# A change to a kernel

A Trainium2 kernel in raw Bass. Each change is traced through the code before it is run; then its result is given, and at the end why.

## The inputs

From the reference program:

~~~python
D_MODEL = 1024
BATCH = 1
SEQ = 512
DEPTH = 1
DEC_BATCH = 8
DEC_SEQ = 16
PAST_LEN = 512
CHUNK = 64
N_PREV_CHUNKS = 8
BAND = (N_PREV_CHUNKS + 1) * CHUNK
SSM_WIDTH = D_MODEL // 2
SSM_GROUP = 16
SSM_GROUPS = SSM_WIDTH // SSM_GROUP
SSM_STATE = 64
ATT_WIDTH = D_MODEL - SSM_WIDTH
ATT_HEAD_DIM = 64
ATT_HEADS = ATT_WIDTH // ATT_HEAD_DIM
REL_CLIP = 128
N_MEM = 256
MEM_HEADS = 4
MEM_HEAD_DIM = D_MODEL // MEM_HEADS
N_GROUPS = 4
EXPERTS_PER_GROUP = 8
N_EXPERTS = N_GROUPS * EXPERTS_PER_GROUP
TOP_K = 2
D_FF_EXPERT = D_MODEL // 4
EPS = 1e-6
F32 = jnp.float32
NEG_INF = -1e30
kernel_name = 'hymba_s5_chunkband_hmoe_stream_step'
~~~

The reference program's inputs, by name, type and shape:

~~~text
x_prompt: float32 [1, 512, 1024]
x_sample: float32 [8, 16, 1024]
mem_prompt: float32 [1, 256, 1024]
cache_attn_k: float32 [1, 8, 512, 8, 64]
cache_attn_v: float32 [1, 8, 512, 8, 64]
state_ssm_re: float32 [1, 8, 32, 64]
state_ssm_im: float32 [1, 8, 32, 64]
cache_mem_k: float32 [1, 8, 256, 4, 256]
cache_mem_v: float32 [1, 8, 256, 4, 256]
norm_mix: float32 [1, 1024]
w_in: float32 [1, 1024, 2048]
ssm_lambda_re: float32 [1, 32, 64]
ssm_lambda_im: float32 [1, 32, 64]
ssm_log_step: float32 [1, 32]
ssm_b_re: float32 [1, 32, 64, 16]
ssm_b_im: float32 [1, 32, 64, 16]
ssm_c_re: float32 [1, 32, 16, 64]
ssm_c_im: float32 [1, 32, 16, 64]
ssm_d: float32 [1, 512]
w_glu: float32 [1, 512, 1024]
att_q_gain: float32 [1, 64]
att_k_gain: float32 [1, 64]
att_rel_bias: float32 [1, 8, 257]
out_norm_ssm: float32 [1, 512]
out_norm_att: float32 [1, 512]
w_out: float32 [1, 1024, 1024]
norm_mem: float32 [1, 1024]
mem_in_norm: float32 [1, 1024]
w_mem_q: float32 [1, 1024, 1024]
w_mem_k: float32 [1, 1024, 1024]
w_mem_v: float32 [1, 1024, 1024]
w_mem_o: float32 [1, 1024, 1024]
mem_q_gain: float32 [1, 256]
mem_k_gain: float32 [1, 256]
norm_ffn: float32 [1, 1024]
router_g_w: float32 [1, 1024, 4]
router_g_b: float32 [1, 4]
router_e_w: float32 [1, 4, 1024, 8]
router_e_b: float32 [1, 4, 8]
exp_w_gate: float32 [1, 32, 1024, 256]
exp_w_up: float32 [1, 32, 1024, 256]
exp_w_down: float32 [1, 32, 256, 1024]
~~~

## The kernel

This version passes the check below. Parts that the changes do not touch are left out, as marked.

~~~python
from contextlib import ExitStack
import numpy as np
import concourse.bass as bass
from concourse import mybir
F32 = mybir.dt.float32
U32 = mybir.dt.uint32
I32 = mybir.dt.int32
ALU = mybir.AluOpType
ACT = mybir.ActivationFunctionType
AXX = mybir.AxisListType.X
P = 128
D = 1024
KT = D // P
TP, TS = 512, 128
NT = (TP + TS) // P
T = NT * P
NB, SQ = 8, 16
# ... lines 18 to 22 left out
G, GC, GS = 32, 16, 64
GP = G // 2
L = 8
NCH = T // L
PCH = TP // L
HALVES = 2
HP = GP // HALVES
# ... lines 30 to 56 left out
    for hf in range(HALVES):
# ... lines 58 to 136 left out
    before = W_LOADS[:W_LOADS.index(u) + 1]
# ... lines 138 to 143 left out
R = CONST + 2560
WORDS = R + 25472
def program(nc, x_t, x_rows, mem_t, mem_rows, dense_w, exp_gu, exp_dn, ck_t, cv, cmk_t, cmv, cols, k_gain, mk_gain,
# ... lines 147 to 149 left out
    with ctx:
        arena = ctx.enter_context(nc.sbuf_tensor("arena", [P, WORDS], F32))
# ... lines 152 to 160 left out
        def at(off, *dims, p0=0, p1=P):
            n = int(np.prod(dims))
            v = arena[p0:p1, off:off + n]
            if len(dims) == 1:
                return v
            names = "abcd"[:len(dims)]
            s = " ".join(names)
            return v.rearrange(f"p ({s}) -> p {s}", **{k: d for k, d in zip(names, dims)})
# ... lines 169 to 216 left out
        y_half = [at(R + 2 * T * i, 2 * T) for i in range(2)]
# ... lines 218 to 221 left out
        Gm = at(R + 4608, HP, 2, P)
        UT = at(R + 6656, G, NCH)
        BL = [at(R + 9216 + 1024 * i, HP, L, GC) for i in range(2)]
        Kt = at(R + 9216, HP, 2, P)
        Wm = [at(R + 11264 + 1152 * i, HP, L + 1, GC) for i in range(2)]
        Kpad = [at(R + 13568 + 1024 * i, 4, 256, p1=GC) for i in range(2)]
        tA = R + 15616
        t1, t2 = (lambda *d: at(tA, *d)), (lambda *d: at(tA + 1152, *d))
        Vr, Vi = at(tA, HP, NCH), at(tA + 640, HP, NCH)
        Sr, Si = at(tA + 1280, HP, NCH), at(tA + 1920, HP, NCH)
        Tr, Ti = at(R + 18176, HP, PCH), at(R + 18688, HP, PCH)
        rho_t = at(R + 19200, HP, PCH)
        wr, wi = at(R + 19712, HP, PCH), at(R + 20224, HP, PCH)
# ... lines 235 to 248 left out
        fin = small(2, GP, NB + 1)
# ... lines 250 to 303 left out
        dve_chain, act_chain, pool_chain = sem("dve_chain"), sem("act_chain"), sem("pool_chain")
        w_landed = [sem(f"w_landed{i}") for i in range(3)]
        names = ("xT_landed xT_rest_landed w0_half_landed x_landed consts_landed ssm_landed rel_landed consts_built x_squared rstd_x_ready hT_ready "
                 "qk_stats qk_factor qk_normed k_stored0 k_stored1 v_stored u_stored0 u_stored1 U_landed U_turned b_ready w_ready "
                 "kpad_ready kt_landed0 kt_landed1 state_ready gelu_sq gelu_arg gelu_th gelu_ready "
# ... lines 309 to 315 left out
        S = {n: sem(n) for n in names}
# ... lines 317 to 327 left out
        chosen, before = rt(NT + 1, NE), rt(NT + 1, NE)
# ... lines 329 to 476 left out
        def _(sp):
# ... lines 478 to 512 left out
            for i in range(8):
# ... lines 514 to 523 left out
                for j in range(L):
                    sp.dma_start(Kt[GC * j:GC * j + GC, 4 * q:4 * q + 4, i % 2, :],
                                 Kpad[i % 2][:, :, P - GC * j:2 * P - GC * j]).then_inc(S[f"kt_landed{i % 2}"], 16)
# ... lines 527 to 529 left out
            sp.wait_ge(S["kt_landed0"], 16 * 32)
            sp.wait_ge(S["kt_landed1"], 16 * 32)
# ... lines 532 to 603 left out
        def _(pe):
# ... lines 605 to 664 left out
            for hf in range(HALVES):
# ... lines 666 to 674 left out
                for i in range(4):
                    ps = claim(pe, ("K", 4 * hf + i)).rearrange("p (a b) -> p a b", a=4)
                    lo = GS * (i % 2)
                    for a in range(4):
                        pr = 4 * (i // 2) + a
                        for r in range(2):
                            last = nc.tensor.matmul(ps[0:GC, a, :], Bb[r][lo:lo + GS, HP * hf + pr, :],
# ... lines 682 to 686 left out
                for i in range(4):
                    ps = claim(pe, ("V", 4 * hf + i))
                    r = i % 2
                    for a in range(4):
                        pr = 4 * (i // 2) + a
                        for g2 in range(2):
                            last = nc.tensor.matmul(ps[GS * g2:GS * g2 + GS, a * NCH:(a + 1) * NCH],
                                                    Gm[:, pr, r, GS * g2:GS * g2 + GS],
                                                    UT[:, 2 * (HP * hf + pr) + g2, :], start=True, stop=True)
                    last.then_inc(product_ready, 1)
                fill(FILL[hf][1])
                pe.wait_ge(S["state_ready"], hf + 1)
                for i in range(4):
# ... lines 700 to 703 left out
                    for a in range(4):
                        pr = 4 * (i // 2) + a
                        nc.tensor.matmul(ps[0:NCH, a, :], UT[:, 2 * (HP * hf + pr) + g2, :], Kt[:, pr, g2, :],
# ... lines 707 to 931 left out
        def _(act):
            n_chain = [0]
            def link(ins):
                n_chain[0] += 1
                ins.then_inc(act_chain, 1)
                act.wait_ge(act_chain, n_chain[0])
# ... lines 938 to 999 left out
            def gelu_square(hf):
                act.wait_ge(drained["YT"], 4 * hf + 4)
                A(gelu_sq[hf], y_half[hf], ACT.Square).then_inc(S["gelu_sq"], 1)
# ... lines 1003 to 1005 left out
            for hf in range(HALVES):
# ... lines 1007 to 1018 left out
                if hf:
                    act.wait_ge(S["state_ready"], 2)
# ... lines 1021 to 1194 left out
        def _(pool):
            n_chain = [0]
            g = nc.gpsimd
            def link(ins):
                n_chain[0] += 1
                ins.then_inc(pool_chain, 1)
                pool.wait_ge(pool_chain, n_chain[0])
# ... lines 1202 to 1239 left out
            pool.wait_ge(S["state_ready"], 2)
            g.dma_start(s_out, fin).then_inc(S["s_stored"], 16)
# ... lines 1242 to 1301 left out
        def _(dve):
            n_chain = [0]
            v = nc.vector
            def link(ins):
                n_chain[0] += 1
                ins.then_inc(dve_chain, 1)
                dve.wait_ge(dve_chain, n_chain[0])
# ... lines 1309 to 1350 left out
            full = [P, GP, GC]
            Fr, Fi = (spread(sm[i].unsqueeze(2), full) for i in (9, 10))
            dve.wait_ge(S["x_squared"], NT)
            cmul(Bb[0], Bb[1], Fr, Fi, bc[:, 0], bc[:, 1], t1(GP, GC), t2(GP, GC))
            for lo, n in ((1, 1), (1, 2), (1, 4)):
                m = {1: 1, 2: 2, 4: 4}[n]
                pr_, pi_ = (spread(Pw[r][:, :, m:m + 1], [P, GP, n]) for r in range(2))
                cmul(Pw[0][:, :, m + 1:m + 1 + n], Pw[1][:, :, m + 1:m + 1 + n], Pw[0][:, :, 1:1 + n], Pw[1][:, :, 1:1 + n],
                     pr_, pi_, t1(GP, n), t2(GP, n))
            for r in range(2):
                for j in range(L):
                    ins = v.tensor_copy(Pv[r][:, :, j], Pw[r][:, :, L - 1 - j])
                link(ins)
            cur = (cosp, sinp)
            for a, b in ((7, 8), (9, 10), (7, 8)):
                cmul(sm[a], sm[b], cur[0], cur[1], cur[0], cur[1], sm[11], sm[12])
                cur = (sm[a], sm[b])
            e8 = cur
            dve.wait_ge(S["rel_landed"], 16)
            link(v.tensor_copy(rel_ext[0:NH, 0:P], spread(rel_ext[0:NH, P:P + 1], [NH, P])))
            link(v.tensor_copy(bias_far[0:NH, :], rel_ext[0:NH, 0:1]))
            v.tensor_scalar(rel_ext[0:NH, :], rel_ext[0:NH, :], bias_far[0:NH, :], None, ALU.subtract).then_inc(S["rel_built"], 1)
            def half_matrices(hf):
                s = slice(HP * hf, HP * hf + HP)
                sh = [P, HP, L, GC]
                br_, bi_ = (spread(Bb[r][:, s, :].unsqueeze(2), sh) for r in range(2))
                pr_, pi_ = (spread(Pv[r][:, s, :].unsqueeze(3), sh) for r in range(2))
                if hf:
                    done(dve, ("Y", 3))
                x, y = t1(HP, L, GC), t2(HP, L, GC)
                v.tensor_tensor(x, br_, pr_, ALU.mult)
                tt(y, bi_, pi_, ALU.mult)
                tt(BL[0], x, y, ALU.subtract)
                v.tensor_tensor(x, br_, pi_, ALU.mult)
                tt(y, bi_, pr_, ALU.mult)
                v.tensor_tensor(BL[1], x, y, ALU.add).then_inc(S["b_ready"], 1)
                dve.wait_ge(S["b_ready"], hf + 1)
            def half_outputs(hf):
                s = slice(HP * hf, HP * hf + HP)
                sh = [P, HP, L + 1, GC]
                cr_, ci_ = (spread(bc[:, 2 + r, s, :].unsqueeze(2), sh) for r in range(2))
                pr_, pi_ = (spread(Pw[r][:, s, :].unsqueeze(3), sh) for r in range(2))
                x, y = t1(HP, L + 1, GC), t2(HP, L + 1, GC)
                v.tensor_tensor(x, cr_, pr_, ALU.mult)
                tt(y, ci_, pi_, ALU.mult)
                tt(Wm[0], x, y, ALU.subtract)
                v.tensor_tensor(x, cr_, pi_, ALU.mult)
                tt(y, ci_, pr_, ALU.mult)
                xf, yf, wf = (a.rearrange("p a b c -> p (a b c)") for a in (x, y, Wm[1]))
                v.scalar_tensor_tensor(wf, xf, -1.0, yf, ALU.mult, ALU.subtract).then_inc(S["w_ready"], 1)
                dve.wait_ge(S["w_ready"], hf + 1)
            def phases(hf):
                s = slice(HP * hf, HP * hf + HP)
                x, y = wr, wi
                v.tensor_copy(Tr[:, :, 0], e8[0][:, s])
                link(v.tensor_copy(Ti[:, :, 0], e8[1][:, s]))
                n = 1
                while n < PCH:
                    a_, b_ = (spread(q[:, :, n - 1:n], [P, HP, n]) for q in (Tr, Ti))
                    cmul(Tr[:, :, n:2 * n], Ti[:, :, n:2 * n], Tr[:, :, 0:n], Ti[:, :, 0:n], a_, b_, x[:, :, 0:n], y[:, :, 0:n])
                    n *= 2
                link(v.tensor_copy(rho_t, spread(sm[6][:, s].unsqueeze(2), [P, HP, PCH])))
                link(v.memset(rho_t[:, :, 0], 0.0))
            def kernels(hf):
                for i in range(4):
                    key = ("K", 4 * hf + i)
                    done(dve, key)
                    kp = Kpad[i % 2]
                    if 4 * hf + i >= 2:
                        dve.wait_ge(S[f"kt_landed{i % 2}"], 16 * 8 * (2 * hf + i // 2))
                    ps = bank(key).rearrange("p (a b) -> p a b", a=4)
                    v.tensor_copy(kp[:, :, P:2 * P], ps[0:GC]).then_inc(drained["K"], 1)
                    dve.wait_ge(drained["K"], 4 * hf + i + 1)
                    gs = HP * hf + 4 * (i // 2)
                    dd = d_tmp[0:GC].rearrange("p (a c) -> p a c", c=GC)
                    dg = dskip.rearrange("p (a g) -> p a g", g=2)[:, gs:gs + 4, i % 2]
                    tt(dd, spread(ident[0:GC, 0:GC].unsqueeze(1), [GC, 4, GC]), spread(dg.unsqueeze(2), [GC, 4, GC]), ALU.mult)
                    v.tensor_tensor(kp[:, :, P:P + GC], kp[:, :, P:P + GC], dd, ALU.add).then_inc(S["kpad_ready"], 1)
            def states(hf):
                s = slice(HP * hf, HP * hf + HP)
# ... lines 1431 to 1440 stand in the diff
                link(v.tensor_tensor_scan(flat(wi), flat(rho_t), flat(zz), 0.0, ALU.mult, ALU.add))
                v.tensor_tensor(z, wr, Tr, ALU.mult)
                tt(zz, wi, Ti, ALU.mult)
                if hf:
                    done(dve, ("Y", 3))
                v.tensor_tensor(Sr[:, :, 1:PCH], z[:, :, 0:PCH - 1], zz[:, :, 0:PCH - 1], ALU.subtract)
                tt(fin[:, 0, s, 0:1], z[:, :, PCH - 1:PCH], zz[:, :, PCH - 1:PCH], ALU.subtract)
                v.tensor_tensor(z, wr, Ti, ALU.mult)
                tt(zz, wi, Tr, ALU.mult)
                v.tensor_tensor(Si[:, :, 1:PCH], z[:, :, 0:PCH - 1], zz[:, :, 0:PCH - 1], ALU.add)
                tt(fin[:, 1, s, 0:1], z[:, :, PCH - 1:PCH], zz[:, :, PCH - 1:PCH], ALU.add)
                v.memset(Sr[:, :, 0:1], 0.0)
                v.memset(Si[:, :, 0:1], 0.0)
                SS = [q[:, :, PCH:NCH].rearrange("p a (b c) -> p a b c", c=2) for q in (Sr, Si)]
                VV = [q[:, :, PCH:NCH].rearrange("p a (b c) -> p a b c", c=2) for q in (Vr, Vi)]
                sh = [P, HP, NB]
                ar_, ai_ = (spread(Pw[r][:, s, L:L + 1], sh) for r in range(2))
                x, y = wr[:, :, 0:NB], wi[:, :, 0:NB]
                zr, zi = z[:, :, 0:NB], zz[:, :, 0:NB]
                v.tensor_copy(SS[0][:, :, :, 0], s0[:, 0, s, :])
                v.tensor_copy(SS[1][:, :, :, 0], s0[:, 1, s, :])
                cmul(zr, zi, s0[:, 0, s, :], s0[:, 1, s, :], ar_, ai_, x, y)
                v.tensor_tensor(SS[0][:, :, :, 1], zr, VV[0][:, :, :, 0], ALU.add)
                tt(SS[1][:, :, :, 1], zi, VV[1][:, :, :, 0], ALU.add)
                cmul(zr, zi, SS[0][:, :, :, 1], SS[1][:, :, :, 1], ar_, ai_, x, y)
                v.tensor_tensor(fin[:, 0, s, 1:NB + 1], zr, VV[0][:, :, :, 1], ALU.add)
                link(v.tensor_tensor(fin[:, 1, s, 1:NB + 1], zi, VV[1][:, :, :, 1], ALU.add))
                link(v.memset(Kpad[0][:, :, 0:P], 0.0))
                v.memset(Kpad[1][:, :, 0:P], 0.0).then_inc(S["state_ready"], 1)
                dve.wait_ge(S["state_ready"], hf + 1)
            def norm_rows(src, dst, ss_ap, f_ap, heads, hd, stats, factor, count, gain, signal, n):
                sh = [P, heads, hd]
                s3 = src.rearrange("p (h d) -> p h d", h=heads)
                d3 = dst.rearrange("p (h d) -> p h d", h=heads)
                tt(dst, src, src, ALU.mult)
                v.tensor_reduce(ss_ap, d3, AXX, ALU.add).then_inc(stats, 1)
                dve.wait_ge(factor, count)
                fb = spread(f_ap.unsqueeze(2), sh)
                if gain is None:
                    v.tensor_tensor(d3, s3, fb, ALU.mult).then_inc(signal, 1)
                else:
                    tt(d3, s3, fb, ALU.mult)
                    v.tensor_tensor(d3, d3, spread(gain.unsqueeze(1), sh), ALU.mult).then_inc(signal, 1)
            dve.wait_ge(S["consts_built"], 1)
            half_matrices(0)
            dve.wait_ge(S["consts_landed"], 16 * 4)
            for i in range(10):
                dve.wait_ge(drained["qk"], i + 1)
                if i >= 2:
                    done(dve, ("qkT", i - 2))
                if i >= 7:
                    dve.wait_ge(S[f"k_stored{i % 2}"], 16 * ((i - 5) // 2))
                norm_rows(raw[i % 2], nrm[i % 2], qss[:, i % 4, :], qf[:, i % 4, :], NH, HD, S["qk_stats"], S["qk_factor"],
                          i + 1, kg if i >= 5 else None, S["qk_normed"], i)
            dve.wait_ge(S["mem_squared"], 2)
            link(v.memset(Kpad[0][:, :, 0:P], 0.0))
            link(v.memset(Kpad[1][:, :, 0:P], 0.0))
            half_outputs(0)
            phases(0)
            dve.wait_ge(S["memT_landed"], 16)
            for k in range(KT):
                ins = v.tensor_scalar(memT[:, k, :], memT[:, k, :], mem_in_norm[:, k:k + 1], None, ALU.mult)
            ins.then_inc(S["memT_ready"], 1)
            dve.wait_ge(S["bias_landed"], 16 * NH)
            link(v.memset(bias_new, NEG))
            v.tensor_copy(bias_new[:, 112:128], bias_s[:, 128:144]).then_inc(S["bias_built"], 1)
            kernels(0)
            states(0)
            phases(1)
            half_matrices(1)
            half_outputs(1)
            kernels(1)
            states(1)
            dve.wait_ge(S["state_ready"], 2)
            for hf in range(2):
                dve.wait_ge(S["gelu_sq"], hf + 1)
                link(v.tensor_scalar(gelu_sq[hf], gelu_sq[hf], 0.044715, 1.0, ALU.mult, ALU.add))
                v.tensor_tensor(gelu_sq[hf], gelu_sq[hf], y_half[hf], ALU.mult).then_inc(S["gelu_arg"], 1)
                dve.wait_ge(S["gelu_th"], hf + 1)
                v.scalar_tensor_tensor(y_half[hf], gelu_sq[hf], 1.0, y_half[hf], ALU.add, ALU.mult).then_inc(S["gelu_ready"], 1)
            done(dve, ("Y", 7))
            for i in range(2):
                dve.wait_ge(S[f"kt_landed{i}"], 16 * 32)
            link(v.memset(qblk, 0.0))
            for a in range(NPAIR):
                for h2 in range(2):
                    lo = HD * h2
                    c0 = (2 * a + h2) * SQ
                    ins = v.tensor_copy(qblk[lo:lo + HD, :, a, c0:c0 + SQ],
                                        qT[lo:lo + HD, a, TP:T].rearrange("p (b s) -> p b s", s=SQ))
            ins.then_inc(S["qblk_ready"], 1)
            dve.wait_ge(S["bias_p_landed"], 16)
            link(v.memset(bias_p[0:CH, :, P + CH:2 * P], NEG))
            for c in range(4):
                dve.wait_ge(drained["gg"], c + 1)
                done(dve, ("gv", c))
                v.scalar_tensor_tensor(ysT[:, c, 0:TP], glu_t[c % 2], 1.0, bank(("gv", c)), ALU.add, ALU.mult).then_inc(drained["gv"], 1)
            def soft_in(i, parts, signal):
                for j, (key, n, b, c0) in enumerate(parts):
                    done(dve, key)
                    ps = bank(key)
                    if b is not None:
                        w = b.shape[-1]
                        link(v.tensor_tensor(ps[:, c0:c0 + w], ps[:, c0:c0 + w], b, ALU.add))
                    if i >= 4 and j == 0 and not mem[0]:
                        dve.wait_ge(S["p_scaled"], i - 3)
                    link(v.tensor_reduce(smax[:, i % 4, j:j + 1], ps[:, 0:n], AXX, ALU.max))
                src = smax[:, i % 4, 0:1]
                if len(parts) == 2:
                    tt(smax[:, i % 4, 0:1], smax[:, i % 4, 0:1], smax[:, i % 4, 1:2], ALU.max)
                v.tensor_scalar(smax[:, i % 4, 2:3], src, -1.0, None, ALU.mult).then_inc(signal, 1)
            def soft_out(i, kinds, two, signal):
# ... lines 1553 to 1974 left out
~~~

## The check

Each version is built for the chip and then run in the instruction-level simulator with its race detector on. The run must end, and the outputs must be finite and agree with the reference within bounds. A version can fail by a data race, a semaphore race, a deadlock, NaN or inf, wrong values, a read of memory that it has not written, or a refusal by the build. The simulator fills memory that was never written with NaN and refuses most reads of bytes that still belong to an earlier tile.

## Change 1, to the kernel above

~~~diff
--- before.py
+++ after.py
@@ -1431,10 +1431,8 @@
                 dve.wait_ge(drained["V"], 4 * hf + 4)
                 vp = [q[:, :, 0:PCH] for q in (Vr, Vi)]
                 x, y = wr, wi
-                z = at(R + 13568, HP, PCH)
-                zz = at(R + 14080, HP, PCH)
-                dve.wait_ge(S["kt_landed0"], 16 * 8 * 2 * (hf + 1))
-                dve.wait_ge(S["kt_landed1"], 16 * 8 * 2 * (hf + 1))
+                z, zz = y_half[1][:, 0:HP * PCH], y_half[1][:, HP * PCH:2 * HP * PCH]
+                z, zz = (q.rearrange("p (a b) -> p a b", a=HP) for q in (z, zz))
                 cmul(z, zz, vp[0], vp[1], Tr, Ti, x, y, conj_b=True)
                 flat = lambda q: q.rearrange("p a b -> p (a b)")
                 v.tensor_tensor_scan(flat(wr), flat(rho_t), flat(z), 0.0, ALU.mult, ALU.add)
~~~

### Trace

1. The diff has one hunk, in `states(hf)` on the Vector queue.
 - It moves `z` and `zz` from R+13568 and R+14080 to slices of `y_half[1]`.
 - It reshapes both to `p a b` with a=8.
 - It deletes the waits on `kt_landed0` and `kt_landed1` for 256·(hf+1).
 - The buffers touched are `Kpad`, `Kt` and `y_half[1]`; the semaphores are the two `kt_landed` ones.

2. Sizes of the new views. HP = 8 and PCH = 64, so each is 512 words. `y_half[1]` spans R+1280 to R+2560. `z` is R+1280..1792 and `zz` is R+1792..2304, inside it. The reshape gives [128, 8, 64], as before, so `z[:, :, 0:NB]`, `flat(z)` and the scan see the same shapes. The operands are fp32 in SBUF starting at partition 0, legal for the Vector engine.

3. Who else holds R+1280..2304? `Gm` starts at R+4608, `UT` at R+6656, `wr` and `wi` at R+19712 and above, so none overlap. `y_half[0]` ends at R+1280, so the first half's results stay clear. Some writers of `y_half[1]` are in lines not printed, but `gelu_square(1)` waits for `drained["YT"]` of 8. The half-1 Y products follow `pe.wait_ge(S["state_ready"], hf + 1)`, which the Vector engine raises after its last use of `z`. Other tenants of this range, if any, are in omitted lines. Nothing printed conflicts.

4. Is `z` written before it is read? `cmul(z, zz, vp[0], vp[1], Tr, Ti, x, y, conj_b=True)` fills all 512 words of each before the scans, and later multiplications rewrite them in full. There is no unwritten read here.

5. What did the removed waits protect? The obvious use was `z` over `Kpad[0]` (R+13568..14592), and that overlap is gone. A second access to `Kpad` remains in `states`: `link(v.memset(Kpad[0][:, :, 0:P], 0.0))`, then `v.memset(Kpad[1][:, :, 0:P], 0.0)`. Their readers are the SP copies of `Kpad[i % 2][:, :, P - GC * j:2 * P - GC * j]`. For j=0 the columns are 128..256. For j=1 they are 112..240, and for j=7 they are 16..144. Seven of eight copies read columns inside 0:P, which the memset writes.

6. Which waits order those copies before the memset at hf=0?
 - `kernels(0)`, i=0 and 1: no kt wait.
 - i=2: `kt_landed0` ≥ 16·8·1 = 128, covering the copies of i=0.
 - i=3: `kt_landed1` ≥ 128, covering i=1.
 - The copies of i=2 and i=3 start only after `kpad_ready` from those trips. They bring the counts to 256 each.
 
 The deleted lines waited for exactly 256. Now nothing printed on the Vector queue waits for them before the memset.

7. Could another wait cover them transitively? `drained["V"]` ≥ 4 comes from products reading `Gm` and `UT`; the printed V loop has no dependency on `Kt` or `Kpad`. The lines between the K and V loops are left out, so a kt wait there cannot be excluded, though V needs none. The Vector chain semaphore orders only Vector instructions. The Trainium skill's DMA page says the full completion increment is the ordering a kernel author has, and that increment is not awaited here.

8. The same question at hf=1. The i=4 trip waits 256 on `kt_landed0`, i=5 waits 256 on `kt_landed1`, and i=6 and 7 wait 384. The copies of i=6 and 7 reach 512, formerly awaited by 256·2. `done(dve, ("Y", 3))` concerns first-half outputs and does not cover them. The final 16·32 waits come after `states(1)`, too late. The memsets write zeros over zeros, so values survive, but the accesses still conflict.

9. Does `Kt` suffer as well? The Tensor queue waits for `state_ready` and then multiplies by `Kt[:, pr, g2, :]`. Formerly `state_ready` implied every `Kt` copy of the half had landed. Now it does not. Lines 700 to 703 are left out and could hold a kt wait, so this second race is likely but not certain. If it happens, stale or partial `Kt` could also spoil values. The `Kpad` race stands regardless of those lines.

10. Deadlock: only waits were removed and all increments remain, so no cycle is added.

11. Weighing. The new buffer appears sound. The removed waits also ordered the `Kpad` memsets after the SP reads of trips 2 and 3, and probably the `Kt` writes before the Tensor reads. The forecast is a data race, first in `states(0)`, between a `Kpad` memset and outstanding copies, or on `Kt` right after. The remaining doubt is an unseen wait on the path to `drained["V"]`.

Verdict before the run: it fails with a data race (chance of passing: 10 in 100).

### Result

The version failed with a data race.

~~~text
RaceCondition: Single-core race (core 0)
WRITE(arena) without proper synchronization with prior op READ(arena) that updates kt_landed0 to 160, but this WRITE only waited on kt_landed0 >= 128. The prior op is SDMA packets on HWDGE queue of SP (qSPDynamicHW) engines 0,1,2,3,4,5,6,7,8,9,10,11,12,13,14,15 (#47 on engine 0).
Prior Instruction I-110 :  SP DMACopy out=[dt.float32@arena_set+887808:[[53120, 16], [256, 4], [1, 128]]] in=[dt.float32@arena_set+41328:[[53120, 16], [256, 4], [1, 128]]] queue=qSPDynamicHW mode=Copy oob_is_err=True cce_op=AluOpType.bypass single_packet=False ant_dge_precooked=False  update:S[kt_landed0]+=16
Current Instruction I-5704 : DVE Memset wait:S[dve_chain]>=129 out=[dt.float32@arena_set+41216:[[53120, 16], [256, 4], [1, 128]]] mode=Const constant=0  update:S[dve_chain]++1
~~~

## Trying a fix

Steps 5 and 6 found this. The count 160 belongs to trip 2's `j=1` copy (offset 41328 − 41216 = column 112); the `Kpad[0]` memset waited only for 128. Both 256·(hf+1) waits belong before the memsets, where they also precede `state_ready`, covering step 9's `Kt` concern.

~~~diff
--- before.py
+++ after.py
@@ -1464,4 +1464,6 @@
                 v.tensor_tensor(fin[:, 0, s, 1:NB + 1], zr, VV[0][:, :, :, 1], ALU.add)
                 link(v.tensor_tensor(fin[:, 1, s, 1:NB + 1], zi, VV[1][:, :, :, 1], ALU.add))
+                dve.wait_ge(S["kt_landed0"], 16 * 8 * 2 * (hf + 1))
+                dve.wait_ge(S["kt_landed1"], 16 * 8 * 2 * (hf + 1))
                 link(v.memset(Kpad[0][:, :, 0:P], 0.0))
                 v.memset(Kpad[1][:, :, 0:P], 0.0).then_inc(S["state_ready"], 1)
~~~

Each half adds two trips of eight copies to either semaphore, so 256 and then 512 cover every `Kpad` read and `Kt` write before the memsets and `state_ready`. The copies depend on `kpad_ready`, already raised in `kernels(hf)`, so no deadlock is expected. The remaining risk is an unprinted tenant of `y_half[1]`, especially in the second half, which the first failure may have hidden. That risk is moderate and a pass is the likelier outcome. Chance of passing: 84 in 100.

The patched version passed the check.

The run confirms that both 256·(hf+1) waits before the memsets close the race and that `y_half[1]` brings no other under the check; the patched version was not run on a chip. This cures the fault. It gives up overlap between the copies and the end of `states`. Dropping the memsets would also end this conflict, but `Kt` would then rest on left-out lines, as does the forecast's claim that the copies depend on `kpad_ready`.

## Why change 1 failed

An engine's write over bytes that a DMA of the SP queue reads has to be ordered after the completion of that DMA, by its own wait or through one that it already stands behind. The Trainium skill's DMA page says only the full completion increment shows that a DMA has finished. Before the change, the deleted waits at the head of `states` gave that order. For the named pair only the checker objects: by the printed code the memset puts zeros over zeros, whatever the copy reads, so for that pair the patch adds order and changes no value.

The trace in hindsight. Steps 5 and 6 decided it, and they hold. Step 8's "zeros over zeros" also holds, and is why values would survive. Step 9 called a `Kt` race "likely but not certain", resting on left-out lines; it stays open, because the patched version waits for those copies before `state_ready` and so does not test it. The doubt in step 7 about an unseen wait before `drained["V"]` is settled against it, since the checker found no such order. The `y_half[1]` placement of step 3, also resting partly on left-out lines, stands in the patched version, which passed.

To carry over. When a scratch buffer is moved and its waits are deleted, list every later write to the old location, here the memsets that restored the margin, and recount the semaphore each needs against reads still in flight.
